# A change to a kernel

A Trainium2 kernel in raw Bass. Each change is traced through the code before it is run; then its result is given, and at the end why.

## The inputs

From the reference program:

~~~python
D_MODEL = 1024
BATCH = 1
SEQ = 512
DEPTH = 2
N_A = DEPTH // 2
N_B = DEPTH - N_A
N_HEADS = 16
HEAD_DIM = D_MODEL // N_HEADS
CONV_W = 31
FFN_DIM = 2816
FFN_CONV_W = 3
PLE_DIM = 256
Q_BLOCK = 128
LN_EPS = 1e-5
DN_ALPHA = (2.0 * DEPTH) ** 0.25
DN_BETA = (8.0 * DEPTH) ** -0.25
DEPTH_2 = 1
HEAD_DIM_2 = 64
ROPE_DIM = HEAD_DIM_2 // 4
ROPE_THETA = 500000.0
DIFF_HEADS = 4
DIFF_V_DIM = 2 * HEAD_DIM_2
NSA_HEADS = 8
NSA_KV_HEADS = 2
NSA_GROUP = NSA_HEADS // NSA_KV_HEADS
N_BRANCH = 3
CMP_BLOCK = 32
CMP_STRIDE = 16
CMP_HIDDEN = 4 * HEAD_DIM_2
SEL_BLOCK = 64
SEL_TOP_N = 16
WINDOW = 512
D_FF = 2816
SEL_Q_CHUNK = 64
MIX_WIDTH = DIFF_HEADS * DIFF_V_DIM + NSA_HEADS * HEAD_DIM_2
IN_SIZES = (DIFF_HEADS * 2 * HEAD_DIM_2, DIFF_HEADS * 2 * HEAD_DIM_2, DIFF_HEADS * DIFF_V_DIM,
            NSA_HEADS * HEAD_DIM_2) + (NSA_KV_HEADS * HEAD_DIM_2,) * 6 + (NSA_HEADS * N_BRANCH,)
IN_WIDTH = sum(IN_SIZES)
EPS = 1e-6
NEG_INF = -1e30
FORCE_SCORE = 1e9
def setup_inputs(seed=0):
    out = dict(first_inputs(seed))
    for name, value in second_inputs(seed + 1).items():
        if name != "x":
            out[name + "_2"] = value
    return out
def setup_inputs(seed=0):
    import zlib
    import numpy as np
    out = dict(_drawn_inputs(seed))
    spreads = {}
    factors = {'a_pw1_b': 4.302,
     'a_ln_g': 4.801,
     'a_ln_b': 4.452,
     'ffn_conv_b': 6.452,
     'lambda_k2_2': 40.875,
     'cmp_pe_k_2': 25.554,
     'a_pw2_b': 3.458}
    for name, (base, spread) in spreads.items():
        noise = np.random.default_rng([zlib.crc32(name.encode()), seed]).standard_normal(out[name].shape)
        drawn = base * np.exp(spread * noise) if base else spread * noise
        out[name] = jnp.asarray(drawn.astype(out[name].dtype))
    for name, factor in factors.items():
        out[name] = (out[name] * factor).astype(out[name].dtype)
    return out
~~~

## The kernel

This version passes the check below. Parts that the changes do not touch are left out, as marked.

~~~python
from contextlib import ExitStack
import concourse.bass as bass
from concourse import mybir
F32 = mybir.dt.float32
F32R = mybir.dt.float32r
BF16 = mybir.dt.bfloat16
ACT = mybir.ActivationFunctionType
ALU = mybir.AluOpType
AX_X = mybir.AxisListType.X
P = 128
S = 512
D = 1024
KT = D // P
F = 2816
FT = F // P
CONV_W = 31
PE_TAPS = 8
POOL_TAPS = 6
DVE_TAPS = CONV_W - PE_TAPS - POOL_TAPS
FINISH_AT = 10
FCONV_W = 3
QT = S // P
DH = 64
LN_EPS = 1e-5
RMS_EPS = 1e-6
ALPHA = 4.0 ** 0.25
NEG = -1e30
SLOTS = 4
LEAD = SLOTS - 1
CMP_BLOCK = 32
CMP_STRIDE = 16
NC = S // CMP_STRIDE - 1
CMP_HID = 256
PAIRS = CMP_BLOCK // 2
NSA_HEADS = 8
DIFF_HEADS = 4
COUNTS = [("pw1", 2 * KT), ("pw2", KT)]
for _l in range(2):
    if _l == 1:
        COUNTS += [("qkv", 3 * KT), ("wo", KT)]
    COUNTS += [(f"ple{_l}", KT + 2), (f"gateup{_l}", 2 * FT), (f"down{_l}", FT)]
COUNTS += [("gateup2", 2 * FT), ("down2", FT), ("hybrid", 7 + 3 * DIFF_HEADS + 4), ("wout", KT), ("gateup3", 2 * FT),
           ("down3", FT)]
PLE_ORDER = [("gate", 0), ("gate", 1), ("proj", 0), ("gate", 2), ("gate", 3), ("gate", 4), ("gate", 5), ("proj", 1),
             ("gate", 6), ("gate", 7)]
CHUNK = {}
NCHUNKS = 0
for _n, _k in COUNTS:
    CHUNK[_n] = NCHUNKS
    NCHUNKS += _k
PARAMS = [("pw1_ba", KT), ("pw1_bg", KT), ("dw_w", KT * CONV_W), ("dw_b", KT), ("aln_g", KT), ("aln_b", KT),
          ("pw2_b", KT), ("mix_g0", KT), ("mix_b0", KT), ("mix_g1", KT), ("mix_b1", KT),
          ("fcw0", FT * FCONV_W), ("fcb0", FT), ("fcw1", FT * FCONV_W), ("fcb1", FT),
          ("ffn_g0", KT), ("ffn_b0", KT), ("ffn_g1", KT), ("ffn_b1", KT),
          ("ff1_pre", KT), ("ff1_post", KT), ("mix_pre", KT), ("mix_post", KT), ("ff2_pre", KT), ("ff2_post", KT),
          ("subln", 1), ("pe_k", PAIRS), ("pe_v", PAIRS), ("w2_k", 2 * DH), ("w2_v", 2 * DH),
          ("lams", 4 * DH)]
PCOL = {}
NPAR = 0
for _n, _k in PARAMS:
    PCOL[_n] = NPAR
    NPAR += _k
CONSTS = [("ident", P), ("mean", P), ("negtri", P), ("negone", P), ("perm", P), ("swap", P), ("maskS", P), ("maskC", P),
          ("eps", 2), ("cadd", QT * NC), ("cmul", QT * NC)]
CCOL = {}
NCON = 0
for _n, _k in CONSTS:
    CCOL[_n] = NCON
    NCON += _k
TILE_W = [512, 384, 256, 128]
TILE_BANK = [0, 1, 2, 1]
TILE_COL = [0, 0, 0, 384]
TILE_OFF = [0, 512, 1024, 896]
SCORE_COLS = 1280
BANKS3 = [(0, 0, 512), (1, 512, 512), (2, 1024, 256)]
ITEMS = [("copy", "kc", 0), ("copy", "vc", 0), ("rope", "ks", 0), ("turn", "vs", 0), ("rope", "kw", 0),
         ("turn", "vw", 0), ("rope", "dq", 0), ("turn", "gates", 0), ("rope", "dk", 0), ("turn", "dv", 0)]
for _h in range(1, DIFF_HEADS):
    ITEMS += [("rope", "dq", _h), ("rope", "dk", _h), ("turn", "dv", _h)]
ITEMS += [("rope", "nq", _j) for _j in range(4)]
NITEMS = len(ITEMS)
ROPES = [i for i, it in enumerate(ITEMS) if it[0] == "rope"]
def item_bank(i):
    return (7, 6, 0)[i % 3] if i < 10 else (6, 7)[i % 2]
TAKEN, FINISHED = {}, {}
for _i, _it in enumerate(ITEMS):
    _before = sum((1 if ITEMS[k][0] == "copy" else 2) for k in range(_i) if item_bank(k) == item_bank(_i))
    TAKEN[_i] = _before + 1
    FINISHED[_i] = _before + (1 if _it[0] == "copy" else 2)
def bank_before(i):
    return TAKEN[i] - 1
MAPS = DIFF_HEADS + NSA_HEADS
TILES = [3, 2, 0, 1]
SCORE_ORDER = [(0, 3), (1, 3), (0, 1), (1, 2), (0, 2), (1, 0), (0, 0), (1, 1)]
SCORE_POS = [[q for m, q in SCORE_ORDER if m == half] for half in range(2)]
PROB_COL = {3: 0, 2: 512, 1: 1024, 0: 896}
PAIRED = 3
LAMBDA_INIT = 0.2
def build_block(nc, ws, xT, pT, params, consts, rope, w1, out):
    with ExitStack() as ctx:
        def sb(name, shape, dt=F32):
            return ctx.enter_context(nc.sbuf_tensor(name, shape, dt))
        def sem(name):
            return ctx.enter_context(nc.semaphore(name))
        def overlay(specs):
            with ExitStack() as sub:
                return [sub.enter_context(nc.sbuf_tensor(n, s, d)) for n, s, d in specs]
        raw, = overlay([("raw", [P, SLOTS, 1024], F32)])
        wL = sb("wL", [P, SLOTS, 1024], F32R)
        wH = sb("wH", [P, SLOTS, 1024], F32R)
        xf = sb("xf", [P, KT, S])
# ... lines 112 to 155 left out
        ps = [banks[:, i, :] for i in range(8)]
# ... lines 157 to 163 left out
        raw_loaded = [sem(f"raw_loaded{j}") for j in range(SLOTS)]
        high_ready = sem("high_ready")
        low_ready = sem("low_ready")
        chunk_done = sem("chunk_done")
# ... lines 168 to 203 left out
        tap10 = sem("tap10")
        gate_scaled = sem("gate_scaled")
        gate_act = sem("gate_act")
        h_made = sem("h_made")
        h_high = sem("h_high")
        h_ready = sem("h_ready")
        q_free = sem("q_free")
        qkv_copied = sem("qkv_copied")
        z_ready = sem("z_ready")
        abs_ready = sem("abs_ready")
        e_ready = sem("e_ready")
        ln_ready = sem("ln_ready")
        sp_ready = sem("sp_ready")
        sp_high = sem("sp_high")
        sp_low = sem("sp_low")
        cum_ready = sem("cum_ready")
        a_ready = sem("a_ready")
        av_ready = sem("av_ready")
        vt_ready = sem("vt_ready")
        m_high = sem("m_high")
        m_ready = sem("m_ready")
        updated = sem("updated")
        w1_loaded = sem("w1_loaded")
        rope_loaded = sem("rope_loaded")
        item_read = {b: sem(f"item_read{b}") for b in (0, 6, 7)}
        second_done = sem("second_done")
        roped = sem("roped")
        rot_ready = sem("rot_ready")
        blocks_ready = sem("blocks_ready")
        swapped = sem("swapped")
        hid_psum = sem("hid_psum")
        hid_ready = sem("hid_ready")
        lam_steps = sem("lam_steps")
        s_ready = [sem(f"s_ready{m}") for m in range(2)]
        max_ready = sem("max_ready")
        p_exp = sem("p_exp")
        coef_ready = sem("coef_ready")
        scaled = sem("scaled")
        weights_ready = sem("weights_ready")
        turned = sem("turned")
        at_ready = sem("at_ready")
        pads_ready = sem("pads_ready")
        cmp_scored = sem("cmp_scored")
        cmp_turned = sem("cmp_turned")
        pct_ready = sem("pct_ready")
        o_ready = sem("o_ready")
        o_copied = sem("o_copied")
        cmp_steps = sem("cmp_steps")
        cmp_sum = sem("cmp_sum")
        cmp_exp = sem("cmp_exp")
        cmp_ready = sem("cmp_ready")
        head_sq = sem("head_sq")
        head_std = sem("head_std")
        head_done = sem("head_done")
        o_turned = sem("o_turned")
        out_done = sem("out_done")
        dv_ready = sem("dv_ready")
        def tile_bank(m, qt):
            return {3: 0, 2: 2, 0: 2, 1: 4}[qt] + (m if qt != 1 else 0)
        def tile_col(m, qt):
            return {3: 0, 2: 0, 0: 384, 1: 256 * m}[qt]
        def turned_block(g, kt, qt):
            return AT[:, g, 1, 3, :] if qt == 0 else AT[:, g, qt - 1, kt, :]
        def sum_bank(j):
            return 6 - j % 2
        def second_count(i):
            return i - 1
        block = ctx.enter_context(nc.Block())
        def fp(ap):
            return ap.bitcast(F32)
        @block.sync
        def _(sp_e):
            for k in range(KT):
                if k < 2:
                    sp_e.dma_start(raw[:, k, :], ws[k]).then_inc(raw_loaded[k], 16)
                sp_e.dma_start(xf[:, k, :], xT[k * P:k * P + P, :]).then_inc(x_loaded[k], 16)
                if k == 3:
                    sp_e.dma_start(con[:], consts).then_inc(in_loaded, 16)
                    sp_e.dma_start(par[:], params).then_inc(in_loaded, 16)
            for c in range(2, SLOTS):
                sp_e.dma_start(raw[:, c, :], ws[c]).then_inc(raw_loaded[c], 16)
            def load(t, j):
                c = t * SLOTS + j
                sp_e.wait_ge(chunk_done, c - SLOTS + 1)
                sp_e.dma_start(raw[:, j, :], ws[bass.ds(c, 1)].rearrange("o p n -> (o p) n"))\
                    .then_inc(raw_loaded[j], 16)
            with sp_e.Fori(1, NCHUNKS // SLOTS) as t:
                for j in range(SLOTS):
                    load(t, j)
            for j in range(NCHUNKS % SLOTS):
                load(NCHUNKS // SLOTS, j)
            for n in range(KT):
                sp_e.wait_ge(updated, 16 + n + 1)
                sp_e.dma_start(out[n * P:n * P + P, :], xf[:, n, :]).then_inc(out_done, 16)
            sp_e.wait_ge(out_done, 16 * KT)
        @block.gpsimd
        def _(pool):
            def split(t, j):
                pool.wait_ge(high_ready, t * SLOTS + (j + 1))
                pool.tensor_tensor(wL[:, j, :], raw[:, j, :], fp(wH[:, j, :]), ALU.subtract).then_inc(low_ready, 1)
            def conv_part(n):
                j = n % 2
                pool.wait_ge(g_high, n + 1)
                pool.tensor_tensor(gL[:, j, :], gpad[:, j, :], fp(gH[:, j, :]), ALU.subtract).then_inc(g_ready, 1)
                pool.wait_ge(conv_free, n + 1)
                for i in range(1, POOL_TAPS):
                    pool.wait_ge(prod_ready, POOL_TAPS * n + i + 1)
                    if i == 1:
                        first = prods[:, 0, :]
                    else:
                        pool.wait_ge(pool_added, (POOL_TAPS - 1) * n + i - 1)
                        first = pool_sum[:, j, :]
                    pool.tensor_tensor(pool_sum[:, j, :], first, prods[:, i, :], ALU.add).then_inc(pool_added, 1)
            pool.wait_ge(low_ready, 2)
            split(0, 2)
            pool.wait_ge(dw_high, 1)
            pool.tensor_tensor(dwL[:], pc("dw_w", 0, KT * CONV_W), fp(dwH[:]), ALU.subtract).then_inc(dw_low, 1)
            for n in range(KT):
                for c in (2 * n + 3, 2 * n + 4):
                    split(c // SLOTS, c % SLOTS)
                conv_part(n)
            c = 2 * KT + 3
            split(c // SLOTS, c % SLOTS)
            with pool.Fori(2 * KT // SLOTS + 1, NCHUNKS // SLOTS) as t:
                for j in range(SLOTS):
                    split(t, j)
            for j in range(NCHUNKS % SLOTS):
                split(NCHUNKS // SLOTS, j)
        NORM = {n: i for i, n in enumerate(["conf", "mix0", "ffn0", "mix1", "ffn1", "ff1_pre", "ff1_post",
                                            "mix_pre", "mix_post", "ff2_pre", "ff2_post"])}
        def squares_of(name):
            return mixer_squares if name == "mix_post" else x_squares
        DIVIDING = {n: len([m for m in list(NORM)[:i] if not m.endswith("pre")]) for n, i in NORM.items()}
        LNORM = ["conf", "mix0", "ffn0", "mix1", "ffn1"]
        FULL = {n: i for i, n in enumerate(["pw2", "down0", "wo", "down1", "down2", "wout", "down3"])}
        XV = {n: i for i, n in enumerate(["in", "mix0", "ffn0", "mix1", "ff1_pre", "mix_pre", "mixer",
                                          "ff2_pre"])}
        XH = {n: i for i, n in enumerate(["in", "mix0", "ffn0", "mix1", "ff1_pre", "mix_pre", "mixer", "ff2_pre"])}
        NUNITS = DIFF_HEADS + NSA_HEADS
        SRC = {n: i for i, n in enumerate(["conf", "mix0", "ffn0", "mix1", "ffn1", "ff1_post", "mix_post",
                                           "ff2_post"])}
        @block.tensor
        def _(pe):
            def three(bank, w, rh, rl, start, stop, c=None):
                slot, cols = w
                pe.matmul(bank, wH[:, slot, cols], rh, start=start, stop=False)
                pe.matmul(bank, wH[:, slot, cols], rl, start=False, stop=False)
                return pe.matmul(bank, wL[:, slot, cols], rh, start=False, stop=stop)
            def tile_product(bank, c, slot, rH=xH, rL=xL):
                pe.wait_ge(low_ready, c + 1)
                for k in range(KT):
                    mm = three(bank, (slot, slice(k * P, k * P + P)), rH[:, k, :], rL[:, k, :],
                               k == 0, k == KT - 1)
                mm.then_inc(chunk_done, 1)
            def first_pair(b0, b1, c, xname, norm=None):
                pe.wait_ge(low_ready, c + 2)
                for k in range(KT):
                    pe.wait_ge(x_ready, 8 * XV[xname] + k + 1)
                    cols = slice(k * P, k * P + P)
                    for i, b in enumerate((b0, b1)):
                        mm = three(b, ((c + i) % SLOTS, cols), xH[:, k, :], xL[:, k, :], k == 0, k == KT - 1)
                        if k == KT - 1:
                            mm.then_inc(chunk_done, 1)
                    if norm:
                        one_square(norm, k, 5)
            def full_product(name, nk, rH, rL, ready, ready_base, banks_free):
                c0 = CHUNK[name]
                def one_k(k, j, first=False, last=False):
                    pe.wait_ge(low_ready, c0 + k + 1)
                    pe.wait_ge(ready, ready_base + k + 1)
                    slot = (c0 + j) % SLOTS
                    rh = rH[:, bass.ds(k, 1), :].rearrange("p o t -> p (o t)")
                    rl = rL[:, bass.ds(k, 1), :].rearrange("p o t -> p (o t)")
                    for n in range(8):
                        if first:
                            banks_free(n)
                        mm = three(ps[n][:], (slot, slice(n * P, n * P + P)), rh, rl, first, last)
                        if last and n < 7:
                            mm.then_inc(bank_done, 1)
                    mm.then_inc(chunk_done, 1)
                before = 1 + (nk - 2) % SLOTS
                steps = (nk - 1 - before) // SLOTS
                for k in range(before):
                    one_k(k, k, first=k == 0)
                with pe.Fori(0, steps) as t:
                    for j in range(SLOTS):
                        one_k(t * SLOTS + (before + j), before + j)
                for k in range(before + steps * SLOTS, nk):
                    one_k(k, k, last=k == nk - 1)
            def mean_product(name, src):
                i = SRC[name]
                if src is xf:
                    for m in range(PAIRED):
                        pe.wait_ge(paired, PAIRED * (i - 1) + m + 1)
                        pe.matmul(ps[0][:], cc("mean"), tmp[:, m, :], start=m == 0, stop=False)
                    for n in range(2 * PAIRED, KT):
                        pe.wait_ge(src_ready, 8 * i + n + 1)
                        mm = pe.matmul(ps[0][:], cc("mean"), src[:, n, :], start=False, stop=n == KT - 1)
                    mm.then_inc(mean_ready, 1)
                    return
                for n in range(KT):
                    pe.wait_ge(src_ready, 8 * i + n + 1)
                    mm = pe.matmul(ps[0][:], cc("mean"), src[:, n, :], start=n == 0, stop=n == KT - 1)
                mm.then_inc(mean_ready, 1)
            def keep_warm(bank, steps):
                for _ in range(steps):
                    pe.matmul(ps[bank][:, 0:3 * P], identB, bcon[:], start=True, stop=True)
            def one_square(name, n, bank):
                pe.wait_ge(squared, 8 * NORM[name] + n + 1)
                pe.matmul(ps[bank][:], cc("mean"), sq[n % 2], start=n == 0, stop=n == KT - 1).then_inc(sumsq, 1)
            def post_sumsq(name):
                squares = squares_of(name)
                pe.wait_ge(src_ready, 8 * SRC[name] + 2)
                for m in range(PAIRED):
                    pe.wait_ge(paired, PAIRED * (SRC[name] - 1) + m + 1)
                    pe.matmul(ps[1][:], cc("mean"), squares[:, 2 * m, :], start=m == 0, stop=False)
                for n in range(2 * PAIRED, KT):
                    pe.wait_ge(squared, 8 * NORM[name] + n + 1)
                    mm = pe.matmul(ps[1][:], cc("mean"), squares[:, n, :], start=False, stop=n == KT - 1)
                mm.then_inc(sumsq, 8)
                if name != "ff2_post":
                    keep_warm(7, 26)
            def sumsq_product(name, bank):
                for n in range(KT):
                    one_square(name, n, bank)
                keep_warm(7, 18)
            def ffn(inst, xname, ple_tiles=0):
                c0 = CHUNK[f"gateup{inst}"]
                def gate_and_up(f, j, c):
                    pe.wait_ge(h_made, f + (24 * inst + 1))
                    tile_product(ps[2 * j][:], c, (c0 + 2 * j) % SLOTS)
                    tile_product(ps[2 * j + 1][:], c + 1, (c0 + 2 * j + 1) % SLOTS)
                if ple_tiles:
                    pe.wait_ge(h_made, 24 * inst + 1)
                    pe.wait_ge(ple_sig, ple_tiles - 2)
                first_pair(ps[0][:], ps[1][:], c0, xname, xname if inst >= 2 else None)
                if ple_tiles:
                    pe.wait_ge(ple_sig, ple_tiles)
                gate_and_up(1, 1, c0 + 2)
                with pe.Fori(1, FT // 2) as t:
                    for j in range(2):
                        gate_and_up(t * 2 + j, j, t * 4 + (c0 + 2 * j))
                def banks_free(n):
                    if n == 0:
                        pe.wait_ge(h_made, 24 * inst + 24)
                full_product(f"down{inst}", FT, hH, hL, h_ready, FT * inst, banks_free)
            def ple(layer, xname):
                pe.wait_ge(p_ready, layer + 1)
                pe.wait_ge(rstd_ready, NORM[xname] + 1)
                c0 = CHUNK[f"ple{layer}"]
                first_pair(ps[0][:], ps[1][:], c0, xname)
                for i, (kind, n) in enumerate(PLE_ORDER[2:]):
                    c = c0 + 2 + i
                    if kind == "gate":
                        if n >= 4:
                            pe.wait_ge(ple_sig, KT * layer + n - 3)
                        tile_product(ps[n % 4][:], c, c % SLOTS)
                        continue
                    pe.wait_ge(low_ready, c + 1)
                    if n:
                        pe.wait_ge(ple_mul, KT * layer + 4)
                    for m in range(4):
                        for k in range(2):
                            cols = slice((2 * m + k) * P, (2 * m + k) * P + P)
                            mm = three(ps[4 + m][:], (c % SLOTS, cols), pH[:, k, :], pL[:, k, :], k == 0, k == 1)
                    mm.then_inc(chunk_done, 1)
            def glu_products(n):
                pe.wait_ge(glu_banks_free, n + 1)
                for i in range(2):
                    c = 2 * n + i
                    tile_product(ps[c % SLOTS][:], c, c % SLOTS)
            def conv_taps(n):
# ... lines 476 to 480 left out
                for tap in range(PE_TAPS):
# ... lines 482 to 484 left out
                    mm = pe.matmul(bank, diagL[:, j, tap, :], high, start=False, stop=tap == PE_TAPS - 1)
                mm.then_inc(conv_done, 1)
# ... lines 487 to 501 left out
            def project(p, j, which):
# ... lines 503 to 507 left out
                tile_product(ps[bank][:], p * 3 + (c0 + which), (c0 + 3 * p + which) % SLOTS)
            def turn_values(p, j):
                pe.wait_ge(qkv_copied, p * 4 + 3)
                for kt in range(QT):
                    mm = pe.transpose(ps[7][:, kt * P:kt * P + P], vT[:, kt * P:kt * P + P], cc("ident"))
                mm.then_inc(vt_ready, 1)
            def scores(p, j):
# ... lines 515 to 520 left out
                for kt in range(QT):
                    for h in range(2):
                        r = slice(DH * h, DH * h + DH)
                        o = TILE_COL[kt]
                        mm = pe.matmul(ps[3 * h + TILE_BANK[kt]][:, o:o + TILE_W[kt]], kT[r, j, kt * P:kt * P + P],
                                       qT[r, j, kt * P:S], start=False, stop=False, skip_group_check=True)
                        if kt == QT - 1:
                            mm.then_inc(z_ready, 1)
# ... lines 529 to 539 left out
            def values(p, j):
                pe.wait_ge(a_ready, p * 6 + 6)
                for kt in range(QT):
                    for h in range(2):
                        r = slice(DH * h, DH * h + DH)
# ... lines 545 to 549 left out
            def pair(p, j, more, first=False):
                if not first:
# ... lines 552 to 563 left out
                if not first:
# ... lines 565 to 574 left out
            for p in range(KT):
                pair(p, p % 2, p < KT - 1, first=p == 0)
# ... lines 577 to 591 left out
            def project_item(i):
# ... lines 593 to 595 left out
                tile_product(ps[b], c0 + i, (c0 + i) % SLOTS)
            def second_step(i):
                b = item_bank(i)
                pe.wait_ge(item_read[b], TAKEN[i])
                if ITEMS[i][0] == "rope":
                    mm = pe.matmul(ps[b], cc("perm"), pre[:, ROPES.index(i) % 2, :], start=True, stop=True)
                else:
                    for t in range(QT):
                        mm = pe.transpose(ps[b][:, t * P:t * P + P], vturn0[:, t * P:t * P + P], cc("ident"))
                mm.then_inc(second_done, 1)
            def hidden_layer():
                pe.wait_ge(blocks_ready, 2)
                pe.wait_ge(w1_loaded, 32)
                for pair_ in range(PAIRS):
                    for kv, blk in ((0, blk_k), (1, blk_v)):
                        mm = pe.matmul(ps[1][DH * kv:DH * kv + 2 * NC, 0:CMP_HID],
# ... lines 612 to 614 left out
                        if pair_ == PAIRS - 1:
                            mm.then_inc(hid_psum, 1)
            def turn_hidden():
                pe.wait_ge(hid_ready, 2)
                for kv in range(2):
                    r = slice(DH * kv, DH * kv + 2 * NC)
                    for m in range(2):
                        mm = pe.transpose(ps[(2, 5)[kv]][:, m * 2 * NC:(m + 1) * 2 * NC], hid[r, m * P:(m + 1) * P],
                                          con[r, CCOL["ident"] + DH * kv:CCOL["ident"] + DH * kv + 2 * NC])
                    mm.then_inc(hid_psum, 1)
            def second_layer():
# ... lines 626 to 630 left out
                for m in range(2):
                    mm = pe.matmul(ps[4][0:DH, 0:DH], hidT[:, 2 + m, :, :].rearrange("p g c -> p (g c)"),
                                   pc("w2_v", DH * m, DH), start=m == 0, stop=m == 1, skip_group_check=True)
                mm.then_inc(hid_psum, 1)
            def scores2(i, q, k):
                for part in (SCORE_ORDER[:2], SCORE_ORDER[2:]):
# ... lines 637 to 642 left out
                    for m, qt in part:
                        r = slice(DH * m, DH * m + DH)
# ... lines 645 to 649 left out
            def turn_maps(i):
                nsa = i >= DIFF_HEADS
                base = QT * i if not nsa else QT * DIFF_HEADS + 8 * (i - DIFF_HEADS)
                for part, tiles in enumerate(((3,), (2, 0), (1,))):
                    pe.wait_ge(weights_ready, base + (1, 3, 4)[part] * (2 if nsa else 1))
                    for m in range(2 if nsa else 1):
                        for qt in tiles:
                            o, f = tile_col(m, qt), PROB_COL[qt]
                            for kt in range(qt + 1):
                                mm = pe.transpose(ps[tile_bank(m, qt)][:, o + kt * P:o + kt * P + P],
                                                  prob[:, m, f + kt * P:f + kt * P + P], cc("ident"))
                    mm.then_inc(turned, 1)
            def weigh_differential(h):
# ... lines 663 to 666 left out
                for qt in range(QT):
                    for kt in range(qt + 1):
                        mm = pe.matmul(ps[5][:, qt * P:qt * P + P], turned_block(0, kt, qt), dvN[:, h % 2, kt, :],
                                       start=qt == 0 and kt == 0, stop=False, skip_group_check=True)
                mm.then_inc(o_ready, 1)
            def compressed_scores():
# ... lines 673 to 675 left out
                for j in range(4):
                    for qt in range(QT):
                        for g in range(2):
                            r = slice(DH * g, DH * g + DH)
                            o = (j * QT + qt) * 32
                            mm = pe.matmul(ps[7 - g][:, o:o + NC], nqT[r, j, qt * P:qt * P + P], kcC[r, 0:NC],
                                           start=j == 0 and qt == 0, stop=False, skip_group_check=True)
                            if j == 3 and qt == QT - 1:
                                mm.then_inc(cmp_scored, 1)
            def turn_compressed(j):
# ... lines 686 to 689 left out
                for qt in range(QT):
                    mm = pe.transpose(ps[7][0:DH, qt * P:qt * P + P],
                                      pc_n[:, j, qt, :, :].rearrange("p g c -> p (g c)"), cc("ident"))
                mm.then_inc(cmp_turned, 1)
            def turn_head(n):
# ... lines 695 to 700 left out
                for qt in range(QT):
                    mm = pe.transpose(ps[b][:, qt * P:qt * P + P], oN[:, qt, n * P:n * P + P], cc("ident"))
                mm.then_inc(o_turned, 1)
            def weigh_pair(i):
# ... lines 705 to 712 left out
                for kt in range(QT):
                    for g in range(2):
                        r = slice(DH * g, DH * g + DH)
# ... lines 716 to 718 left out
                for g in range(2):
                    r = slice(DH * g, DH * g + DH)
# ... lines 721 to 784 left out
        def _(act):
            def load_p(layer):
                act.dma_start(pf[:], pT[layer].rearrange("(k p) t -> p k t", p=P)).then_inc(p_loaded, 16)
            def high(c, t=0):
                act.wait_ge(raw_loaded[c % SLOTS], t * 16 + 16 * (c // SLOTS + 1))
                act.activation(wH[:, c % SLOTS, :], raw[:, c % SLOTS, :], ACT.Copy).then_inc(high_ready, 1)
            def high_after(c, t=0):
                act.wait_ge(chunk_done, t * SLOTS + (c + 1))
                high(c + LEAD, t)
            def highs(name):
                c0, n = CHUNK[name], dict(COUNTS)[name] - 1
                n = min(n, NCHUNKS - LEAD - c0)
                with act.Fori(0, n // SLOTS) as t:
                    for j in range(SLOTS):
                        high_after(c0 + j, t)
                act.preload_act_table_set("natural_log_exp_and_others")
                for j in range(n // SLOTS * SLOTS, n):
# ... lines 802 to 824 left out
            def squares(name, src, ready, base):
                for n in range(KT):
                    act.wait_ge(ready, base + (n + 1))
# ... lines 828 to 839 left out
            def layer_norm(name, src, g, b, before=None):
# ... lines 841 to 847 left out
                for n in range(KT + 2):
                    if name == "ffn1":
# ... lines 850 to 853 left out
                        if n == 3:
                            high_after(CHUNK[before] + dict(COUNTS)[before] - 1)
# ... lines 856 to 859 left out
                    if name != "conf":
# ... lines 861 to 867 left out
                        if n == 3:
                            high_after(CHUNK[before] + dict(COUNTS)[before] - 1)
# ... lines 870 to 876 left out
            def ple(layer):
                c0 = CHUNK[f"ple{layer}"]
                act.preload_act_table(ACT.Sigmoid)
                for i, (kind, n) in enumerate(PLE_ORDER):
                    act.wait_ge(chunk_done, c0 + i + 1)
# ... lines 882 to 943 left out
            def copy_qkv(p, j, which):
                act.wait_ge(chunk_done, CHUNK["qkv"] + 3 * p + which + 1)
# ... lines 946 to 959 left out
            def softplus_log(p, h, first):
                act.wait_ge(z_ready, p * 2 + (h + 1))
                if not first:
# ... lines 963 to 973 left out
            def probabilities(p, h, first):
                act.wait_ge(cum_ready, p * 2 + (h + 1))
                if not first:
# ... lines 977 to 979 left out
            def pair(p, j, more, first=False):
                softplus_log(p, 0, first)
                softplus_end(p, 0)
                softplus_log(p, 1, first)
# ... lines 984 to 990 left out
                probabilities(p, 0, first)
                probabilities(p, 1, first)
# ... lines 993 to 1003 left out
            for p in range(KT):
                pair(p, p % 2, p < KT - 1, first=p == 0)
# ... lines 1006 to 1012 left out
            def pre_norm(name, base, before):
                for n in range(KT):
                    if n == 3:
                        high_after(CHUNK[before] + dict(COUNTS)[before] - 1)
# ... lines 1017 to 1026 left out
            act.wait_ge(chunk_done, CHUNK["down2"] + FT)
# ... lines 1028 to 1056 left out
            for kv in range(2):
                r = slice(DH * kv, DH * kv + 2 * NC)
# ... lines 1059 to 1070 left out
            for g in range(2):
                r = slice(32 * g, 32 * g + 32)
# ... lines 1073 to 1144 left out
        def _(dve):
# ... lines 1146 to 1148 left out
            for c in range(2):
                dve.wait_ge(high_ready, c + 1)
                dve.tensor_tensor(wL[:, c, :], raw[:, c, :], fp(wH[:, c, :]), ALU.subtract).then_inc(low_ready, 1)
# ... lines 1152 to 1156 left out
            def take_banks(name, fn):
                for n in range(KT):
                    if n < 7:
                        dve.wait_ge(bank_done, 7 * FULL[name] + n + 1)
                    else:
                        dve.wait_ge(chunk_done, CHUNK[name] + dict(COUNTS)[name])
# ... lines 1163 to 1207 left out
            def ple_tiles(layer):
                for n in range(KT):
                    dve.wait_ge(ple_sig, KT * layer + n + 1)
                    dve.wait_ge(chunk_done, CHUNK[f"ple{layer}"] + PLE_ORDER.index(("proj", n // 4)) + 1)
# ... lines 1212 to 1219 left out
            def ffn(inst):
# ... lines 1221 to 1224 left out
                with dve.Fori(0, FT // 2) as t:
                    for j in range(2):
# ... lines 1227 to 1236 left out
                        else:
                            dve.wait_ge(chunk_done, t * 4 + (c0 + 2 * j + 1))
# ... lines 1239 to 1241 left out
                        dve.wait_ge(chunk_done, t * 4 + (c0 + 2 * j + 2))
# ... lines 1243 to 1250 left out
            steps = DVE_TAPS + 2
            def finish_conv(n):
                dve.wait_ge(conv_done, n + 1)
                dve.wait_ge(taps, steps * (n + 1))
# ... lines 1255 to 1257 left out
            for n in range(KT):
                j = n % 2
                dve.wait_ge(glu_sig, n + 1)
                dve.wait_ge(chunk_done, 2 * n + 2)
# ... lines 1262 to 1266 left out
                for i in range(DVE_TAPS):
                    tap = PE_TAPS + POOL_TAPS + i
                    w, g = pc("dw_w", n * CONV_W + tap), gpad[:, j, tap:tap + S]
                    if i >= 2:
                        dve.wait_ge(taps, steps * n + i - 1)
                    elif n:
                        dve.wait_ge(taps, steps * n)
# ... lines 1274 to 1283 left out
                dve.wait_ge(taps, steps * n + DVE_TAPS)
                dve.tensor_tensor(tmp[:, n, :], tmp[:, n, :], sums[DVE_TAPS % 2], ALU.add).then_inc(taps, 1)
                dve.wait_ge(taps, steps * n + DVE_TAPS + 1)
# ... lines 1287 to 1363 left out
            def take_item(i):
                kind, name, h = ITEMS[i]
                b = item_bank(i)
                dve.wait_ge(chunk_done, hybrid0 + i + 1)
# ... lines 1368 to 1377 left out
            def finish_copy(i):
                dve.wait_ge(swapped, i + 1)
                blk = (blk_k, blk_v)[i]
                for odd in range(2):
                    r = slice(DH * odd, DH * odd + DH)
# ... lines 1383 to 1437 left out
            def combine(h):
# ... lines 1439 to 1446 left out
                for t, qt in enumerate(TILES):
                    f = slice(PROB_COL[qt], PROB_COL[qt] + qt * P + P)
                    dve.tensor_scalar(prob[:, 1, f], prob[:, 1, f], st[:, 24 + t:25 + t], None, ALU.mult)\
                        .then_inc(scaled, 1)
                for t, qt in enumerate(TILES):
                    f = slice(PROB_COL[qt], PROB_COL[qt] + qt * P + P)
# ... lines 1453 to 1455 left out
            def scale_weights(i):
                j, branch = (i - DIFF_HEADS) // 2, (i - DIFF_HEADS) % 2
                base = 2 * DIFF_HEADS + 2 * (i - DIFF_HEADS)
                for step, (lo, hi) in enumerate(((0, 2), (2, 8))):
# ... lines 1460 to 1462 left out
                    for k in range(lo, hi):
                        t, g = k // 2, k % 2
                        qt = TILES[t]
                        f = slice(PROB_COL[qt], PROB_COL[qt] + qt * P + P)
# ... lines 1467 to 1650 left out
~~~

## The check

Each version is built for the chip and then run in the instruction-level simulator with its race detector on. The run must end, and the outputs must be finite and agree with the reference within bounds. A version can fail by a data race, a semaphore race, a deadlock, NaN or inf, wrong values, a read of memory that it has not written, or a refusal by the build. The simulator fills memory that was never written with NaN and refuses most reads of bytes that still belong to an earlier tile.

## Change 1, to the kernel above

~~~diff
--- before.py
+++ after.py
@@ -284,7 +284,7 @@
                 sp_e.dma_start(raw[:, c, :], ws[c]).then_inc(raw_loaded[c], 16)
             def load(t, j):
                 c = t * SLOTS + j
-                sp_e.wait_ge(chunk_done, c - SLOTS + 1)
+                sp_e.wait_ge(low_ready, c - SLOTS + 1)
                 sp_e.dma_start(raw[:, j, :], ws[bass.ds(c, 1)].rearrange("o p n -> (o p) n"))\
                     .then_inc(raw_loaded[j], 16)
             with sp_e.Fori(1, NCHUNKS // SLOTS) as t:
~~~

### Trace

1. The diff has one hunk, in `load(t, j)` on the sync queue. The guard before the DMA into `raw[:, j, :]` goes from `chunk_done >= c - SLOTS + 1` to `low_ready >= c - SLOTS + 1`. It touches the `raw` slots, `raw_loaded[j]` and the wait on `low_ready`. Shapes, indices and buffers stay the same.

2. The counts: COUNTS sums to 24 + 76 + 32 + 76 + 66 + 23 + 8 + 66 = 371 chunks. The Fori runs t = 1 to 91, and three loads follow with t = 92. The first load is c = 4, slot 0, now waiting `low_ready >= 1`. A middle one, t = 40, j = 2, is c = 162 and waits for 159. The last, c = 370, slot 2, waits for 367. Each asks for the subtract of chunk c - 4, the chunk previously in that slot.

3. Who increments `low_ready`? The vector engine does so twice, for chunks 0 and 1. GpSimd begins with `pool.wait_ge(low_ready, 2)` and then runs one `split` per chunk in order. The two producers are separated by that wait. Each Q7 core works through its queue in order and an instruction completes when all eight cores have, so the count follows the chunk number. No ambiguous increment appears for the new wait.

4. Can the wait starve? Chunk c - 4's subtract needs `high_ready`, which needs that chunk's load, already issued. Later highs wait on `chunk_done` for earlier chunks, which the tensor engine still supplies. The new wait is met before the old one would have been, so it adds no cycle.

5. Are reads of `raw` as a source finished? `high` reads `raw[:, c % SLOTS, :]` and increments `high_ready`. The subtract waits for that count, reads `raw` and `wH`, and increments `low_ready`. So at `low_ready >= c - 3` both source reads of chunk c - 4 are complete. `raw_loaded[j]` also has only one DMA in flight, because `high` waited for the full 16 of the old load. As a separate buffer, `raw` would be free here.

6. Is `raw` a separate buffer? Its allocation is `raw, = overlay([("raw", [P, SLOTS, 1024], F32)])`. `overlay` opens a local `ExitStack`, enters the tensor and returns from inside the `with`, so the space is given back on return. The next line is `wL = sb("wL", [P, SLOTS, 1024], F32R)`, held for the whole kernel. Both take 4 * 1024 * 4 = 16384 bytes per partition, so `wL` takes the bytes just released. Slot j of `raw` is slot j of `wL`, and the subtract `wL[:, j, :] = raw[:, j, :] - fp(wH[:, j, :])` is in place.

7. What does the new guard then leave open? After the subtract, those bytes hold the low part of chunk c - 4, which the tensor engine must still read. `tile_product` waits `low_ready >= c + 1`, then `three` reads `wL[:, slot, cols]` for k = 0 to 7; only the last matmul increments `chunk_done`. For c = 4, the sync queue waits `low_ready >= 1` and overwrites slot 0, while chunk 0's product waits for the same `low_ready >= 1` and reads slot 0. Both are released by one increment, and nothing orders the DMA write against the matmul reads. `chunk_done >= 1` was that order.

8. Does another wait on the sync queue supply it? Between the initial loads and c = 4 there is none, and the other sync waits, on `updated` and `out_done`, come after all loads. In the middle, c = 162 goes out once chunk 158 is split, while chunk 158's matmuls may not have begun. The high of c = 162 does wait for `chunk_done`, in `high_after`, but that protects `wH` and the next subtract, not the DMA's own write into the shared bytes.

9. The effect on values: the low terms of a product could become full-size raw weights of chunk c, giving finite wrong numbers. `wH` stays intact, since `high(c + LEAD)` follows `chunk_done >= c + 1`.

10. Ranking: the unordered DMA write against the tensor reads of `wL` is present on every schedule from the first load in the Fori, c = 4, and the race detector meets it before any output is compared. Wrong values would come only after that. No build rule is touched and no cycle arises. The forecast is a data race between the load into `raw` and the matmuls on `wL`.

Verdict before the run: it fails with a data race (chance of passing: 4 in 100).

### Result

The version read memory that it had not written, or went out of bounds.

~~~text
RuntimeError: Attempt to read data for sbuf tensor wL (id: 7) accessed memory that's potentially conflicting with
  - raw (line 107, 
~~~

## Why change 1 failed

Another version passed the same check. Against the failing version:

~~~diff
--- before.py
+++ after.py
@@ -26,6 +26,7 @@
 ALPHA = 4.0 ** 0.25
 NEG = -1e30
 SLOTS = 4
+TAIL = 2
 LEAD = SLOTS - 1
 CMP_BLOCK = 32
 CMP_STRIDE = 16
@@ -284,7 +285,7 @@
                 sp_e.dma_start(raw[:, c, :], ws[c]).then_inc(raw_loaded[c], 16)
             def load(t, j):
                 c = t * SLOTS + j
-                sp_e.wait_ge(low_ready, c - SLOTS + 1)
+                sp_e.wait_ge(chunk_done, c - SLOTS + 1)
                 sp_e.dma_start(raw[:, j, :], ws[bass.ds(c, 1)].rearrange("o p n -> (o p) n"))\
                     .then_inc(raw_loaded[j], 16)
             with sp_e.Fori(1, NCHUNKS // SLOTS) as t:
@@ -368,7 +369,7 @@
                         one_square(norm, k, 5)
             def full_product(name, nk, rH, rL, ready, ready_base, banks_free):
                 c0 = CHUNK[name]
-                def one_k(k, j, first=False, last=False):
+                def one_k(k, j, first=False):
                     pe.wait_ge(low_ready, c0 + k + 1)
                     pe.wait_ge(ready, ready_base + k + 1)
                     slot = (c0 + j) % SLOTS
@@ -377,19 +378,27 @@
                     for n in range(8):
                         if first:
                             banks_free(n)
-                        mm = three(ps[n][:], (slot, slice(n * P, n * P + P)), rh, rl, first, last)
-                        if last and n < 7:
+                        mm = three(ps[n][:], (slot, slice(n * P, n * P + P)), rh, rl, first, False)
+                    mm.then_inc(chunk_done, 1)
+                def last_chunks():
+                    pe.wait_ge(low_ready, c0 + nk)
+                    pe.wait_ge(ready, ready_base + nk)
+                    for n in range(8):
+                        for k in range(nk - TAIL, nk):
+                            mm = three(ps[n][:], ((c0 + k) % SLOTS, slice(n * P, n * P + P)), rH[:, k, :], rL[:, k, :],
+                                       False, k == nk - 1)
+                            if n == 7:
+                                mm.then_inc(chunk_done, 1)
+                        if n < 7:
                             mm.then_inc(bank_done, 1)
-                    mm.then_inc(chunk_done, 1)
-                before = 1 + (nk - 2) % SLOTS
-                steps = (nk - 1 - before) // SLOTS
+                before = 1 + (nk - 1 - TAIL) % SLOTS
+                steps = (nk - TAIL - before) // SLOTS
                 for k in range(before):
                     one_k(k, k, first=k == 0)
                 with pe.Fori(0, steps) as t:
                     for j in range(SLOTS):
                         one_k(t * SLOTS + (before + j), before + j)
-                for k in range(before + steps * SLOTS, nk):
-                    one_k(k, k, last=k == nk - 1)
+                last_chunks()
             def mean_product(name, src):
                 i = SRC[name]
                 if src is xf:
~~~

`overlay` enters `raw` in a local `ExitStack` and returns inside the `with`, so its space is released. The next allocation, `wL = sb("wL", ...)`, has the same 16384 bytes per partition. The message itself shows that `wL` and `raw` conflict. Slot j of both is therefore one set of bytes: first the loaded weights, then, after the in-place subtract, the low part read by the matmuls.

The edited guard `low_ready >= c - SLOTS + 1` lets the DMA for chunk c into `raw[:, j, :]` as soon as chunk c - 4 is split, which can be before `three` has read `wL` for it. The DMA makes those bytes `raw`'s again, and a later read of `wL` is refused. That rule, which refuses most reads of bytes that belong to another tensor, comes from the check's description and the message. The reader is likely a matmul in `three`, the only printed reader of `wL`; the message names no engine or chunk.

Hunk 2 restores `chunk_done >= c - SLOTS + 1`, incremented by the last matmul of that chunk. This cures the fault. A chip would be harmed too: the Trainium skill's overview calls unsynchronised access to the same memory a real hazard, and the low terms could be multiplied from new raw weights (not run).

The trace in hindsight. Steps 6 to 8 reach the cause. Step 10 went wrong: "the race detector meets it before any output is compared". It assumed an unordered pair must be reported as a data race. The check also "refuses most reads of bytes that still belong to an earlier tile", and step 6 had already shown two tensor names on one address. A DMA write under the name `raw` followed by a read under `wL` meets that test directly, whatever the race detector might say afterwards.

Step 7 also claims too much with "Both are released by one increment". `tile_product` does wait for `low_ready >= c + 1`, but `first_pair` waits for `low_ready >= c + 2` and for `x_ready`. `XV` has an entry `"in"`, so chunk 0 likely goes through `first_pair`, though the call is not printed. That would delay the reads further and widen the gap. The counts in step 2 (371 chunks, t = 1 to 91, three remaining loads) recount correctly.

To carry over. When a load's guard is moved to an earlier semaphore, check whether its buffer shares bytes with a differently named tensor that is read later. If it does, and the load's write comes before that read, the simulator can refuse the read under the other name, as here, rather than report a data race.
